# A change to a kernel

A Trainium2 kernel in Tile. Each change is traced through the code before it is run; then its result is given, and at the end why.

## The inputs

From the reference program:

~~~python
D_MODEL = 1024
BATCH = 1
SEQ = 512
DEPTH = 2
S5_WIDTH = D_MODEL // 2
S5_GROUP = 16
S5_GROUPS = S5_WIDTH // S5_GROUP
S5_STATE = 64
DT_MIN = 1e-3
DT_MAX = 1e-1
SB_WIDTH = D_MODEL - S5_WIDTH
SB_HEAD_DIM = 64
SB_HEADS = SB_WIDTH // SB_HEAD_DIM
SB_BLOCK = 128
EVEN_IN = S5_WIDTH + 3 * SB_WIDTH
CONV_WIDTH = D_MODEL
CONV_SIZE = 31
FFN_HIDDEN = 4 * D_MODEL
N_EVEN = (DEPTH + 1) // 2
N_ODD = DEPTH // 2
DEEPNORM_ALPHA = (2 * DEPTH) ** 0.25
DEEPNORM_BETA = (8 * DEPTH) ** -0.25
LN_EPS = 1e-5
kernel_name = "s5_stickbreak_conformer_deepnorm_hybrid"
~~~

The reference program's inputs, by name, type and shape:

~~~text
x: float32 [1, 512, 1024]
ln1_g: float32 [2, 1024]
ln1_b: float32 [2, 1024]
ln2_g: float32 [2, 1024]
ln2_b: float32 [2, 1024]
ffn_w1: float32 [2, 1024, 4096]
ffn_b1: float32 [2, 4096]
ffn_w2: float32 [2, 4096, 1024]
ffn_b2: float32 [2, 1024]
mix_w_in: float32 [1, 1024, 2048]
mix_b_in: float32 [1, 2048]
s5_lambda_re: float32 [1, 32, 64]
s5_lambda_im: float32 [1, 32, 64]
s5_log_dt: float32 [1, 32]
s5_b_re: float32 [1, 32, 64, 16]
s5_b_im: float32 [1, 32, 64, 16]
s5_c_re: float32 [1, 32, 16, 64]
s5_c_im: float32 [1, 32, 16, 64]
s5_d: float32 [1, 512]
s5_w_glu: float32 [1, 512, 1024]
s5_b_glu: float32 [1, 1024]
mix_w_out: float32 [1, 1024, 1024]
mix_b_out: float32 [1, 1024]
conv_w_pw1: float32 [1, 1024, 2048]
conv_b_pw1: float32 [1, 2048]
conv_w_dw: float32 [1, 31, 1024]
conv_b_dw: float32 [1, 1024]
conv_ln_g: float32 [1, 1024]
conv_ln_b: float32 [1, 1024]
conv_w_pw2: float32 [1, 1024, 1024]
conv_b_pw2: float32 [1, 1024]
~~~

## The kernel

This version passes the check below.

~~~python
import math
from contextlib import ExitStack
import concourse.bass as bass
import concourse.tile as tile
from concourse import mybir
from concourse.masks import make_identity
from concourse._compat import with_exitstack
F32 = mybir.dt.float32
F32R = mybir.dt.float32r
I32 = mybir.dt.int32
AF = mybir.ActivationFunctionType
ALU = mybir.AluOpType
PSUM = bass.MemoryType.PSUM
P = 128
T = 512
H = 256
D = 1024
KT = D // P
ALPHA = 4.0 ** 0.25
EPS = 1e-5
MAGIC = 12582912.0
LOG2E = 1.4426950408889634
LN2HI = 0.693359375
LN2LO = -2.12194440e-4
INV2PI = 0.15915494309189535
C1 = 6.28125
C2 = 0.0019350051879882812
C3 = 3.0199159819e-07
TWOPI = 6.2831850
GELU_C = 0.7978845608028654
GELU_A = 0.044715
CONV = 31
PE_TAPS = ((10,) * 6 + (12, 14), (10,) * 6 + (14, 14))
DBUFS = 6
SPLIT_TILES = 2
GLU_FIRST = True
FFN_BLOCKS = ((8, 8, 8, 8), (8, 8, 8, 4, 4))
LEAD = 5
MIX_BUFS = (3, 4, 1, 4, 3)
ORDER = "q0 s0 s1 q1 a0 s2 s3 q2 gelu a1 q3 a2 glu a3".split()
class Weights:
    def __init__(self, tc, ahead):
        self.tc, self.nc, self.ahead = tc, tc.nc, ahead
        self.slots, self.units, self.raw, self.urgent, self.fence = [], [], None, True, None
        self.done, self.got, self.chunk, self.ready = 0, 0, {}, {}
    def add_slots(self, pool, n):
        self.slots += [(pool, len(self.slots) + i) for i in range(n)]
    def prep_to(self, n):
        if self.urgent:
            with self.tc.high_priority():
                self._prep(n)
        else:
            self._prep(n)
    def _prep(self, n):
        nc = self.nc
        while self.done < min(n, len(self.units)):
            key, src, nk, ncol, off, width = self.units[self.done]
            if key not in self.chunk:
                raw = self.raw.tile([P, nk, width], F32, tag="raw", name=f"raw{self.done}", bufs=2)
                nc.sync.dma_start(raw, src)
                self.chunk[key] = raw
            raw = self.chunk[key][:, :, off : off + ncol]
            pool, s = self.slots[self.done % len(self.slots)]
            hi = pool.tile([P, nk, ncol], F32R, tag=f"whi{s}", name=f"whi{self.done}", bufs=1)
            lo = pool.tile([P, nk, ncol], F32R, tag=f"wlo{s}", name=f"wlo{self.done}", bufs=1)
            i0 = nc.scalar.copy(hi, raw).ins
            i1 = nc.vector.tensor_sub(lo, raw, hi.bitcast(F32)).ins
            if self.fence:
                self.tc.add_manual_dep(i0, self.fence[0], NOSYNC, reason="behind the layer norm")
                self.tc.add_manual_dep(i1, self.fence[1], NOSYNC, reason="behind the layer norm")
            self.ready[self.done] = (hi, lo)
            self.done += 1
    def next(self):
        self.prep_to(self.got + 1 + self.ahead)
        r = self.ready.pop(self.got)
        self.got += 1
        return r
def units_of(name, w, k0, nk, cols, width):
    ncol = 1024 // nk
    out = []
    for c in cols:
        base = c // width * width
        src = w[k0 * P : (k0 + nk) * P, base : base + width].rearrange("(k p) n -> p k n", p=P)
        out.append(((name, k0, base), src, nk, ncol, c - base, width))
    return out
SET = {AF.Sin: "trig_and_small", AF.Exp: "natural_log_exp_and_others", AF.Ln: "natural_log_exp_and_others",
       AF.Tanh: "sigmoid_and_others", AF.Sigmoid: "sigmoid_and_others", AF.Silu: "silu_and_others",
       AF.Abs_reciprocal_sqrt: "abs_reciprocal_sqrt_and_small"}
NOSYNC = mybir.DependencyInfo(mybir.DependencyClass.NoSync, mybir.DependencyReason.DATA)
class Act:
    def __init__(self, tc):
        self.tc, self.nc, self.cur, self.load, self.run = tc, tc.nc, None, None, []
    def __call__(self, out, in_, func, **kw):
        want = SET.get(func)
        if want is None:
            return self.nc.scalar.activation(out, in_, func, **kw).ins
        if want != self.cur:
            load = self.nc.scalar.preload_act_table_set(want).ins
            for name in self.run:
                self.tc.add_manual_dep(load, name, NOSYNC, reason="table set")
            self.cur, self.load, self.run = want, load, []
        ins = self.nc.scalar.activation(out, in_, func, **kw).ins
        self.tc.add_manual_dep(ins, self.load.name, NOSYNC, reason="table set")
        self.run.append(ins.name)
@with_exitstack
def kernel_body(ctx: ExitStack, tc: tile.TileContext, a: dict, out: bass.AP):
    nc = tc.nc
    act = Act(tc)
    V, S, G, PE = nc.vector, nc.scalar, nc.gpsimd, nc.tensor
    cst = ctx.enter_context(tc.tile_pool(name="cst", bufs=1))
    pgp = ctx.enter_context(tc.tile_pool(name="pgp", bufs=1))
    def const(shape, name, dt=F32):
        return cst.tile(shape, dt, tag=name, name=name)
    def page(name, dt=F32R):
        return pgp.tile([P, T], dt, tag="pg", name=name, bufs=24)
    X = [const([P, T], f"X{j}") for j in range(KT)]
    ident = const([P, P], "ident")
    make_identity(nc, ident)
    cf = const([P, P], "cf")
    ones = const([P, P], "ones")
    negs = const([P, P], "negs", F32R)
    tri = const([P, P], "tri", F32R)
    V.memset(ones, 1.0 / D)
    V.memset(cf, -1.0)
    V.tensor_copy(negs, cf)
    G.affine_select(cf, cf, pattern=[[-1, P]], compare_op=ALU.is_ge, fill=0.0, base=0, channel_multiplier=1)
    V.tensor_copy(tri, cf)
    cb = const([P, 2], "cb")
    V.memset(cb[:, 0:1], EPS)
    V.memset(cb[:, 1:2], math.pi / 2)
    eps_c, hpi_c = cb[:, 0:1], cb[:, 1:2]
    vecs = ["s5_b_glu", "mix_b_out", "ln1_g", "ln1_b", "ln2_g", "ln2_b", "ffn_b1", "ffn_b2",
            "conv_b_pw1", "conv_b_dw", "conv_ln_g", "conv_ln_b", "conv_b_pw2"]
    vrow, nrow = {}, 0
    for n in vecs:
        vrow[n] = nrow
        nrow += a[n].shape[0] * a[n].shape[1] // P
    PV = const([P, nrow], "PV")
    bq8 = const([P, 4], "bq8")
    PB = const([P, 16], "PB")
    def pv(n, i):
        if n == "mix_b_in":
            return PB[:, i : i + 1]
        return PV[:, vrow[n] + i : vrow[n] + i + 1]
    def split(hi, lo, src, eng=None):
        S.copy(hi, src)
        (eng or V).tensor_sub(lo, src, hi.bitcast(F32))
    def gemm(ps, w, ksl, xs, c0, c1, start=True, stop=True):
        hi, lo = w
        n = len(xs)
        for k in range(n):
            xh, xl = xs[k]
            for i, (u, v) in enumerate(((hi, xh), (hi, xl), (lo, xh))):
                PE.matmul(ps[:, c0:c1], u[:, k, ksl], v[:, c0:c1],
                          start=start and k == 0 and i == 0, stop=stop and k == n - 1 and i == 2)
    wpool = ctx.enter_context(tc.tile_pool(name="mw", bufs=1))
    mix = ExitStack()
    mps = mix.enter_context(tc.tile_pool(name="mps", bufs=2, space=PSUM))
    att = mix.enter_context(tc.tile_pool(name="att", bufs=2))
    s5 = mix.enter_context(tc.tile_pool(name="s5", bufs=1))
    w_in, w_glu, w_out = a["mix_w_in"][0], a["s5_w_glu"][0], a["mix_w_out"][0]
    units = units_of("u", w_in, 0, 8, range(0, 512, 128), 128)
    for o in ORDER:
        if o[0] == "q":
            for s in range(1, 4):
                units += units_of("qkv", w_in, 0, 8, [512 * s + 128 * int(o[1])], 128)
        elif o == "glu":
            for j in range(2):
                units += units_of("glu", w_glu, 0, 4, [256 * j], 256)
                units += units_of("glu", w_glu, 0, 4, [512 + 256 * j], 256)
    units += units_of("mo", w_out, 0, 4, range(0, D, 256), 256)
    def psum(tag, name, bufs):
        return mps.tile([P, T], F32, tag=tag, name=name, bufs=bufs)
    def mm(name):
        return psum("mm", name, MIX_BUFS[0])
    def zz(name):
        return psum("z", name, MIX_BUFS[1])
    def s5ps(name):
        return psum("z", name, MIX_BUFS[1])
    nat = s5.tile([96, P], F32, tag="nat", name="nat")
    V.memset(nat, 0.0)
    brow = s5.tile([16, P], F32, tag="brow", name="brow")
    S.dma_start(nat[0:16, :], a["s5_lambda_re"][0].rearrange("(r g) n -> r (g n)", g=2))
    S.dma_start(nat[16:32, :], a["s5_lambda_im"][0].rearrange("(r g) n -> r (g n)", g=2))
    nsm = s5.tile([96, 34], F32, tag="nsm", name="nsm")
    S.dma_start(nsm[32:48, 0:2], a["s5_log_dt"][0].rearrange("(r g) -> r g", g=2))
    S.dma_start(nsm[64:80, 0:32], a["s5_d"][0].rearrange("(r f) -> r f", f=32))
    S.dma_start(brow, a["mix_b_in"].rearrange("a (r f) -> (a r) f", f=P))
    V.tensor_copy(nat[32:48].rearrange("r (g n) -> r g n", g=2), nsm[32:48, 0:2].unsqueeze(2).broadcast_to([16, 2, 64]))
    V.tensor_copy(nat[64:80].rearrange("r (t f) -> r t f", t=4), nsm[64:80, 0:32].unsqueeze(1).broadcast_to([16, 4, 32]))
    xin = []
    with tc.high_priority():
        for j in range(KT):
            xt = att.tile([P, 4, P], F32, tag=("spt", "wt", "q", "k")[j % 4], name=f"xin{j}", bufs=(MIX_BUFS[3], MIX_BUFS[4], 2, 2)[j % 4])
            nc.sync.dma_start(xt, a["x"][0][:, P * j : P * (j + 1)].rearrange("(b p) f -> p b f", p=P))
            xin.append(xt)
    W = Weights(tc, 2)
    W.add_slots(wpool, 3)
    W.raw, W.units = s5, units
    W._prep(2)
    Braw = s5.tile([P, 2, 16, 16], F32, tag="Braw", name="Braw")
    Craw = [s5.tile([P, 4, P], F32, tag="sp", name=f"Craw{i}", bufs=6) for i in range(2)]
    for i, n in enumerate(("re", "im")):
        nc.sync.dma_start(Braw[:, i], a[f"s5_b_{n}"][0].rearrange("(r g) n q -> (g n) r q", g=2))
        csrc = a[f"s5_c_{n}"][0].rearrange("(i g) p n -> (g p) i n", i=4)
        for h in range(2):
            nc.sync.dma_start(Craw[i][:, :, h * 64 : (h + 1) * 64], csrc)
    rows = s5.tile([P, 2, P], F32, tag="sp", name="rows", bufs=6)
    V.memset(rows, 0.0)
    for n in vecs:
        src = a[n].rearrange("a (r f) -> (a r) f", f=P)
        r0, m = vrow[n], a[n].shape[0] * a[n].shape[1] // P
        done = 0
        while done < m:
            half, at = divmod(r0 + done, P)
            c = min(m - done, P - at)
            nc.sync.dma_start(rows[at : at + c, half, :], src[done : done + c])
            done += c
    parp = zz("parp")
    PE.transpose(parp[:, :96], nat, ident[:96, :96])
    PE.transpose(parp[:, 96:112], brow, ident[:16, :16])
    par = s5.tile([P, 96], F32, tag="par", name="par")
    V.tensor_copy(par, parp[:, :96])
    V.tensor_copy(PB, parp[:, 96:112])
    V.tensor_scalar(bq8, PB[:, 4:8], 0.125, None, op0=ALU.mult)
    xs = []
    for j in range(KT):
        ps = (mm if j % 2 else s5ps)(f"xT{j}")
        for b in range(4):
            last = PE.transpose(ps[:, b * P : (b + 1) * P], xin[j][:, b, :], ident).ins
        xh, xl = page(f"x0h{j}"), page(f"x0l{j}")
        split(xh, xl, ps)
        G.tensor_tensor(X[j], xh.bitcast(F32), xl.bitcast(F32), op=ALU.add)
        xs.append((xh, xl))
    Cd = s5.tile([P, 2, 16, 16], F32, tag="Cd", name="Cd")
    with tc.issue_after(last):
        for i in range(2):
            cp = zz(f"cp{i}")
            for b in range(4):
                PE.transpose(cp[:, b * P : (b + 1) * P], Craw[i][:, b, :], ident)
            cv = cp.rearrange("p (r g q) -> p r g q", g=2, q=16)
            for h in range(2):
                hp = slice(h * 64, h * 64 + 64)
                V.tensor_copy(Cd[hp, i], cv[hp, :, h, :])
    LR, LI, LDT, DD = par[:, 0:16], par[:, 16:32], par[:, 32:48], par[:, 64:80]
    cnt = [0]
    def small(w=16, dt=F32):
        cnt[0] += 1
        return s5.tile([P, w], dt, tag=f"sm{cnt[0]}", name=f"sm{cnt[0]}")
    def ts(o, x, s1, s2, op0, op1):
        V.tensor_scalar(o, x, s1, s2, op0=op0, op1=op1)
        return o
    def tt(o, x, y, op):
        V.tensor_tensor(o, x, y, op=op)
        return o
    def stt(o, x, s, y, op0, op1):
        V.scalar_tensor_tensor(o, x, s, y, op0=op0, op1=op1)
        return o
    def exps(x):
        xc = ts(small(), x, -87.0, 88.0, ALU.max, ALU.min)
        k = ts(small(), xc, LOG2E, MAGIC, ALU.mult, ALU.add)
        ts(k, k, MAGIC, None, ALU.subtract, ALU.bypass)
        r = stt(small(), k, -LN2HI, xc, ALU.mult, ALU.add)
        stt(r, k, -LN2LO, r, ALU.mult, ALU.add)
        s = ts(small(), r, 1.0 / math.factorial(8), None, ALU.mult, ALU.bypass)
        for n in range(7, 0, -1):
            stt(s, s, 1.0 / math.factorial(n), r, ALU.add, ALU.mult)
        ki = ts(small(16, I32), k, 127.0, 8388608.0, ALU.add, ALU.mult)
        p2 = ki.bitcast(F32)
        e = stt(small(), s, 1.0, p2, ALU.add, ALU.mult)
        m = tt(small(), s, p2, ALU.mult)
        em1 = stt(small(), p2, -1.0, m, ALU.add, ALU.add)
        return e, em1
    ts(LR, LR, -1e-4, None, ALU.min, ALU.bypass)
    dt, _ = exps(LDT)
    er, em1 = exps(tt(small(), LR, dt, ALU.mult))
    th = tt(small(), LI, dt, ALU.mult)
    kk = ts(small(), th, INV2PI, MAGIC, ALU.mult, ALU.add)
    ts(kk, kk, MAGIC, None, ALU.subtract, ALU.bypass)
    for c in (C1, C2, C3):
        stt(th, kk, -c, th, ALU.mult, ALU.add)
    sn, cs, ab = small(), small(), small()
    act(sn, th, AF.Sin, scale=0.5)
    act(ab, th, AF.Abs)
    act(cs, ab, AF.Sin, bias=hpi_c, scale=-0.5)
    t1 = tt(small(), er, sn, ALU.mult)
    mi = stt(small(), t1, 2.0, cs, ALU.mult, ALU.mult)
    tt(t1, t1, sn, ALU.mult)
    mr = stt(small(), t1, -2.0, em1, ALU.mult, ALU.add)
    d2, t2 = small(), small()
    tt(d2, LR, LR, ALU.mult)
    tt(t2, LI, LI, ALU.mult)
    tt(d2, d2, t2, ALU.add)
    V.reciprocal(d2, d2)
    cr, ci = small(), small()
    tt(cr, mr, LR, ALU.mult)
    tt(t2, mi, LI, ALU.mult)
    tt(cr, cr, t2, ALU.add)
    tt(cr, cr, d2, ALU.mult)
    tt(ci, mi, LR, ALU.mult)
    tt(t2, mr, LI, ALU.mult)
    tt(ci, ci, t2, ALU.subtract)
    tt(ci, ci, d2, ALU.mult)
    PW = s5.tile([P, 2, 5, 16], F32, tag="PW", name="PW")
    V.memset(PW[:, 0, 0, :], 1.0)
    V.memset(PW[:, 1, 0, :], 0.0)
    ts(PW[:, 0, 1, :], mr, 1.0, None, ALU.add, ALU.bypass)
    V.tensor_copy(PW[:, 1, 1, :], mi)
    def cmul(oR, oI, xR, xI, yR, yI, shape):
        m = [s5.tile(shape, F32, tag=f"cm{len(shape)}{i}", name="cm") for i in range(2)]
        tt(m[0], xR, yR, ALU.mult)
        tt(m[1], xI, yI, ALU.mult)
        oR(m[0], m[1])
        tt(m[0], xR, yI, ALU.mult)
        tt(m[1], xI, yR, ALU.mult)
        oI(m[0], m[1])
    def sub_to(o):
        return lambda x, y: tt(o, x, y, ALU.subtract)
    def add_to(o):
        return lambda x, y: tt(o, x, y, ALU.add)
    for k in (2, 3, 4):
        h = 1 if k < 4 else 2
        cmul(sub_to(PW[:, 0, k, :]), add_to(PW[:, 1, k, :]), PW[:, 0, k - h, :], PW[:, 1, k - h, :],
             PW[:, 0, h, :], PW[:, 1, h, :], [P, 16])
    EE = s5.tile([P, 2, 4, 16], F32, tag="EE", name="EE")
    crb, cib = cr.unsqueeze(1).broadcast_to([P, 4, 16]), ci.unsqueeze(1).broadcast_to([P, 4, 16])
    def rev(o, op):
        def f(x, y):
            for k in range(4):
                tt(o[:, 3 - k, :], x[:, k, :], y[:, k, :], op)
        return f
    cmul(rev(EE[:, 0], ALU.subtract), rev(EE[:, 1], ALU.add), PW[:, 0, 0:4, :], PW[:, 1, 0:4, :], crb, cib, [P, 4, 16])
    r4, u4, uh, ul = small(), small(), small(), small()
    tt(r4, er, er, ALU.mult)
    tt(r4, r4, r4, ALU.mult)
    ts(u4, th, 4.0 * INV2PI, None, ALU.mult, ALU.bypass)
    ts(kk, u4, MAGIC, MAGIC, ALU.add, ALU.subtract)
    tt(u4, u4, kk, ALU.subtract)
    ts(uh, u4, 4096.0, MAGIC, ALU.mult, ALU.add)
    ts(uh, uh, MAGIC, 1.0 / 4096.0, ALU.subtract, ALU.mult)
    tt(ul, u4, uh, ALU.subtract)
    cii = s5.tile([P, P], I32, tag="cii", name="cii")
    G.iota(cii, pattern=[[1, P]], base=0, channel_multiplier=0)
    cix = s5.tile([P, P], F32, tag="cix", name="cix")
    V.tensor_copy(cix, cii)
    def q4(x, q):
        return x[:, 4 * q : 4 * q + 4]
    def spage(name, tag="sp", bufs=6):
        return s5.tile([P, 4, P], F32, tag=tag, name=name, bufs=bufs)
    tabs = []
    for q in range(4):
        fa, fb, fr = spage(f"fa{q}"), spage(f"fb{q}"), spage(f"fr{q}")
        cb4 = cix.unsqueeze(1).broadcast_to([P, 4, P])
        V.tensor_tensor(fa, cb4, q4(uh, q).unsqueeze(2).broadcast_to([P, 4, P]), op=ALU.mult)
        V.tensor_tensor(fb, cb4, q4(ul, q).unsqueeze(2).broadcast_to([P, 4, P]), op=ALU.mult)
        ts(fr, fa, MAGIC, MAGIC, ALU.add, ALU.subtract)
        V.tensor_tensor(fa, fa, fr, op=ALU.subtract)
        V.tensor_tensor(fa, fa, fb, op=ALU.add)
        ts(fr, fa, MAGIC, MAGIC, ALU.add, ALU.subtract)
        V.tensor_tensor(fa, fa, fr, op=ALU.subtract)
        tc_, ts_ = spage(f"tc{q}", "tabc", 4), spage(f"ts{q}", "tabs", 4)
        act(ts_, fa, AF.Sin, scale=TWOPI)
        act(fb, fa, AF.Abs)
        act(tc_, fb, AF.Sin, bias=hpi_c, scale=-TWOPI)
        tabs.append((tc_, ts_))
    Gx = s5.tile([P, 2, 4, 4, 2, 16], F32, tag="Gx", name="Gx")
    Cx = s5.tile([P, 2, 4, 5, 2, 16], F32, tag="Cx", name="Cx")
    Tx = s5.tile([P, 4, P], F32, tag="Tx", name="Tx")
    Sx = s5.tile([P, 2, 4, P], F32, tag="Sx", name="Sx")
    for t_ in (Gx, Cx, Tx, Sx):
        V.memset(t_, 0.0)
    U = s5.tile([P, 16, P], F32, tag="U", name="U")
    vv = []
    def halves(o, op, neg=False):
        def f(x, y):
            for h in range(2):
                hp = slice(h * 64, h * 64 + 64)
                dst = o[hp, :, :, h, :]
                if neg:
                    stt(dst, x[hp], -1.0, y[hp], ALU.mult, op)
                else:
                    tt(dst, x[hp], y[hp], op)
        return f
    def s5_quarter(q):
        bR, bI = (q4(Braw[:, i], q).unsqueeze(2).broadcast_to([P, 4, 4, 16]) for i in range(2))
        eR, eI = (EE[:, i, :, 4 * q : 4 * q + 4].rearrange("p t r -> p r t").unsqueeze(3).broadcast_to([P, 4, 4, 16])
                  for i in range(2))
        cmul(halves(Gx[:, 0], ALU.subtract), halves(Gx[:, 1], ALU.add), eR, eI, bR, bI, [P, 4, 4, 16])
        cR, cI = (q4(Cd[:, i], q).unsqueeze(2).broadcast_to([P, 4, 5, 16]) for i in range(2))
        pR, pI = (PW[:, i, :, 4 * q : 4 * q + 4].rearrange("p t r -> p r t").unsqueeze(3).broadcast_to([P, 4, 5, 16])
                  for i in range(2))
        cmul(halves(Cx[:, 0], ALU.subtract), halves(Cx[:, 1], ALU.subtract, True), pR, pI, cR, cI, [P, 4, 5, 16])
        gt = []
        for i in range(2):
            gp = s5ps(f"gp{q}{i}")
            for r in range(4):
                PE.transpose(gp[:, r * P : (r + 1) * P], Gx[:, i, r].rearrange("p t g q -> p (t g q)"), ident)
            g_ = spage(f"gt{q}{i}", f"gt{i}", 1)
            S.copy(g_, gp.rearrange("p (r c) -> p r c", r=4))
            gt.append(g_)
        tp = s5ps(f"tp{q}")
        for r in range(4):
            for t in range(4):
                for i in range(2):
                    PE.matmul(tp[32 * t : 32 * t + 32, r * P + 32 * t : (r + 1) * P],
                              Gx[:, i, r, 3].rearrange("p g q -> p (g q)"),
                              Cx[:, i, r, 0 : 4 - t].rearrange("p t g q -> p (t g q)"),
                              start=i == 0, stop=i == 1, tile_position=(0, 32 * t))
        tpv = tp.rearrange("p (r c) -> p r c", r=4)
        for t in range(4):
            pp = slice(32 * t, 32 * t + 32)
            V.tensor_copy(Tx[pp, :, 32 * t :], tpv[pp, :, 32 * t :])
        co, si = tabs[q]
        vR, vI = s5ps(f"vR{q}"), s5ps(f"vI{q}")
        for r in range(4):
            PE.matmul(vR[:, r * P : (r + 1) * P], gt[0][:, r], U[:, 4 * q + r], start=True, stop=True)
        for r in range(4):
            PE.matmul(vI[:, r * P : (r + 1) * P], gt[1][:, r], U[:, 4 * q + r], start=True, stop=True)
        vRv, vIv = (x.rearrange("p (r c) -> p r c", r=4) for x in (vR, vI))
        m1, m2, m3, m4 = (spage(f"m{k}{q}") for k in range(4))
        tt(m1, vRv, co, ALU.mult)
        tt(m4, vRv, si, ALU.mult)
        tt(m2, vIv, si, ALU.mult)
        tt(m3, vIv, co, ALU.mult)
        G.tensor_tensor(m1, m1, m2, op=ALU.add)
        G.tensor_tensor(m3, m3, m4, op=ALU.subtract)
        for r in range(4):
            rb = r4[:, 4 * q + r : 4 * q + r + 1].broadcast_to([P, P])
            V.tensor_tensor_scan(m2[:, r], rb, m1[:, r], 0.0, op0=ALU.mult, op1=ALU.add)
            V.tensor_tensor_scan(m4[:, r], rb, m3[:, r], 0.0, op0=ALU.mult, op1=ALU.add)
        n1, n2 = spage(f"n1{q}"), spage(f"n2{q}")
        tt(m1, m2, co, ALU.mult)
        G.tensor_tensor(n1, m4, si, op=ALU.mult)
        tt(m3, m4, co, ALU.mult)
        G.tensor_tensor(n2, m2, si, op=ALU.mult)
        tt(Sx[:, 0, :, 1:], m1[:, :, : P - 1], n1[:, :, : P - 1], ALU.subtract)
        tt(Sx[:, 1, :, 1:], m3[:, :, : P - 1], n2[:, :, : P - 1], ALU.add)
        yp = s5ps(f"yp{q}")
        for r in range(4):
            o = yp[:, r * P : (r + 1) * P]
            PE.matmul(o, Tx[:, r], U[:, 4 * q + r], start=True, stop=False)
            for i in range(2):
                PE.matmul(o, Cx[:, i, r, 1:5].rearrange("p t g q -> p (t g q)"), Sx[:, i, r], start=False, stop=i == 1)
        for r in range(4):
            stt(U[:, 4 * q + r], U[:, 4 * q + r], DD[:, 4 * q + r : 4 * q + r + 1], yp[:, r * P : (r + 1) * P], ALU.mult, ALU.add)
        vv.append(U[:, 4 * q : 4 * q + 4])
    def in_proj(tile_i, name):
        w = W.next()
        ps = mm(name)
        gemm(ps, w, slice(0, P), xs, 0, T)
        return ps, pv("mix_b_in", tile_i)
    u0 = mm("u0")
    gemm(u0, W.next(), slice(0, P), xs, 0, T)
    Ud = [tc.dram_tile([P, T], F32, name=f"Ud{j}") for j in range(4)]
    for j in range(4):
        ps, b = in_proj(j, f"u{j}") if j else (u0, pv("mix_b_in", 0))
        up = att.tile([P, T], F32, tag="wt", name=f"ue{j}", bufs=MIX_BUFS[4])
        act(up.rearrange("p (t c) -> p c t", t=4), ps.rearrange("p (c t) -> p c t", t=4), AF.Identity, bias=b)
        nc.sync.dma_start(Ud[j], up)
        for t in range(4):
            nc.sync.dma_start(U[32 * t : 32 * t + 32, 4 * j : 4 * j + 4, :],
                              Ud[j].rearrange("(r f) (t c) -> t f r c", r=4, t=4)[t])
    pvp = zz("pvp")
    for i in range(2):
        PE.transpose(pvp[:, i * P : (i + 1) * P], rows[:, i, :], ident)
    V.tensor_copy(PV, pvp[:, :nrow])
    def qkv(p):
        r = []
        for s, n in enumerate("qkv"):
            ps, b = in_proj(4 + 4 * s + p, f"{n}{p}")
            t_ = att.tile([P, T], F32, tag=n, name=f"{n}{p}")
            if s == 0:
                act(t_, ps, AF.Identity, bias=bq8[:, p : p + 1], scale=0.125)
            else:
                act(t_, ps, AF.Identity, bias=b)
            r.append(t_)
        return r
    cat = [None] * KT
    def attention(p, q_, k_, v_):
        vps = zz(f"vt{p}")
        for b in range(4):
            PE.transpose(vps[:, b * P : (b + 1) * P], v_[:, b * P : (b + 1) * P], ident)
        vt = att.tile([P, 4, P], F32, tag="vt", name=f"vt{p}")
        V.tensor_copy(vt, vps.rearrange("p (b c) -> p b c", b=4))
        av = psum("av", f"av{p}", MIX_BUFS[2])
        for h in range(2):
            R = slice(64 * h, 64 * h + 64)
            sps = {}
            for kb in range(3, -1, -1):
                N, c0, nm = T - P * kb, P * kb, f"{p}{h}{kb}"
                z = zz(f"z{nm}")
                PE.matmul(z[:, :N], k_[R, c0 : c0 + P], q_[R, c0:], start=True, stop=True)
                sp = att.tile([P, T], F32, tag="spt", name=f"sp{nm}", bufs=MIX_BUFS[3])[:, :N]
                act(sp, z[:, :N], AF.Abs)
                act(sp, sp, AF.Exp, scale=-1.0)
                act(sp, sp, AF.Ln, bias=1.0)
                stt(sp, z[:, :N], 0.0, sp, ALU.max, ALU.add)
                G.affine_select(sp[:, :P], sp[:, :P], pattern=[[1, P]], compare_op=ALU.is_gt, fill=0.0,
                                base=0, channel_multiplier=-1)
                hi = att.tile([P, N], F32R, tag=f"sh{kb}", name=f"sh{nm}", bufs=1)
                lo = att.tile([P, N], F32R, tag=f"sl{kb}", name=f"sl{nm}", bufs=1)
                V.tensor_copy(hi, sp)
                V.tensor_sub(lo, sp, hi.bitcast(F32))
                sps[kb] = (hi, lo)
                for k2 in range(3, kb - 1, -1):
                    for i in range(2):
                        PE.matmul(z[:, P * (k2 - kb) : N], tri if k2 == kb else negs, sps[k2][i],
                                  start=False, stop=k2 == kb and i == 1, skip_group_check=True)
                w_ = att.tile([P, T], F32, tag="wt", name=f"w{nm}", bufs=MIX_BUFS[4])[:, :N]
                act(w_, z[:, :N], AF.Exp)
                G.affine_select(w_[:, :P], w_[:, :P], pattern=[[1, P]], compare_op=ALU.is_gt, fill=0.0,
                                base=0, channel_multiplier=-1)
                PE.matmul(av[R, c0:], vt[:, kb, R], w_, start=kb == 3, stop=kb == 0, skip_group_check=True)
        ch, cl = page(f"ch{p}"), page(f"cl{p}")
        split(ch, cl, av)
        cat[4 + p] = (ch, cl)
    ys = []
    def gelu():
        Yd = [tc.dram_tile([P, T], F32, name=f"Yd{j}") for j in range(4)]
        for q in range(4):
            g1 = spage(f"g1{q}")
            act(g1, vv[q], AF.Square)
            ts(g1, g1, GELU_A, 1.0, ALU.mult, ALU.add)
            tt(g1, g1, vv[q], ALU.mult)
            act(g1, g1, AF.Tanh, scale=GELU_C)
            stt(g1, g1, 1.0, vv[q], ALU.add, ALU.mult)
            for t in range(4):
                nc.sync.dma_start(Yd[q].rearrange("(r f) (t c) -> t f r c", r=4, t=4)[t], g1[32 * t : 32 * t + 32])
            yf = att.tile([P, T], F32, tag="wt", name=f"yf{q}", bufs=MIX_BUFS[4])
            nc.sync.dma_start(yf, Yd[q])
            yh, yl = page(f"yh{q}"), page(f"yl{q}")
            act(yh, yf, AF.Copy, scale=0.5)
            stt(yl, yf, 0.5, yh.bitcast(F32), ALU.mult, ALU.subtract)
            ys.append((yh, yl))
    def glu():
        for j in range(2):
            wv, wg = W.next(), W.next()
            for i in range(2):
                m, sl = 2 * j + i, slice(i * P, (i + 1) * P)
                pg_, pv_ = mm(f"gg{m}"), mm(f"gv{m}")
                gemm(pg_, wg, sl, ys, 0, T)
                gemm(pv_, wv, sl, ys, 0, T)
                sg = spage(f"sg{m}").rearrange("p r c -> p (r c)")
                act(sg, pg_, AF.Sigmoid, bias=pv("s5_b_glu", 4 + m))
                o = spage(f"go{m}").rearrange("p r c -> p (r c)")
                stt(sg, pv_, pv("s5_b_glu", m), sg, ALU.add, ALU.mult)
                V.tensor_copy(o.rearrange("p (c t) -> p t c", t=4), sg.rearrange("p (t c) -> p t c", t=4))
                ch, cl = page(f"gh{m}"), page(f"gl{m}")
                split(ch, cl, o)
                cat[m] = (ch, cl)
    hq = {}
    for o in ORDER:
        if o[0] == "q":
            hq[o[1]] = qkv(int(o[1]))
        elif o[0] == "a":
            attention(int(o[1]), *hq[o[1]])
        elif o[0] == "s":
            s5_quarter(int(o[1]))
        elif o == "gelu":
            gelu()
        else:
            glu()
    def accum(nps, xk, name, ncol, first=True, cols=((0, T),)):
        nj = ncol // P
        ws = []
        for c0, c1 in cols:
            for j in range(KT):
                if len(ws) <= j // nj:
                    ws.append(W.next())
                ps = nps(f"ac{name}{c0}{j}")
                gemm(ps, ws[j // nj], slice((j % nj) * P, (j % nj + 1) * P), xk, c0, c1)
                x = X[j][:, c0:c1]
                if first:
                    stt(x, x, ALPHA, ps[:, c0:c1], ALU.mult, ALU.add)
                else:
                    tt(x, x, ps[:, c0:c1], ALU.add)
    accum(mm, cat[0:4], "mo", 256)
    mix.close()
    wp2 = ctx.enter_context(tc.tile_pool(name="w2", bufs=1))
    hid = ctx.enter_context(tc.tile_pool(name="hid", bufs=1))
    nps_ = ctx.enter_context(tc.tile_pool(name="nps", bufs=6, space=PSUM))
    sps_ = ctx.enter_context(tc.tile_pool(name="stp", bufs=2, space=PSUM))
    HALVES = ((0, H), (H, T))
    PAD = CONV - 1
    def nps(name):
        return nps_.tile([P, T], F32, tag="n", name=name)
    def stp(name):
        return sps_.tile([P, T], F32, tag="st", name=name)
    def hpage(name, dt=F32R, w=T):
        return hid.tile([P, PAD + T + 2], dt, tag="hid", name=name, bufs=16)[:, :w]
    def tmp(name, dt=F32):
        return hid.tile([P, T], dt, tag="tmp", name=name, bufs=8)
    def new_x(name):
        return [(page(f"{name}h{j}"), page(f"{name}l{j}")) for j in range(KT)]
    units = units_of("mo", w_out, 4, 4, range(0, D, 256), 512)
    for layer in range(2):
        if layer:
            for j in range(0, D, 128):
                units += units_of("pw1", a["conv_w_pw1"][0], 0, 8, [j], 256)
                units += units_of("pw1", a["conv_w_pw1"][0], 0, 8, [D + j], 256)
            units += units_of("pw2", a["conv_w_pw2"][0], 0, 8, range(0, D, 128), 256)
        k0 = 0
        for nb in FFN_BLOCKS[layer]:
            units += units_of(f"f1{layer}", a["ffn_w1"][layer], 0, 8, range(k0 * P, (k0 + nb) * P, 128), 256)
            if layer == 0:
                units += units_of("f20", a["ffn_w2"][0], k0, nb, range(0, D, 1024 // nb), 256 if nb == 8 else 512)
            else:
                for c in (0, 512):
                    for k in range(k0, k0 + nb, 2):
                        units += units_of("f21", a["ffn_w2"][1], k, 2, [c], 512)
            k0 += nb
    W.add_slots(wp2, 5)
    W.raw, W.urgent, W.ahead = wp2, False, 5
    W.units += units
    class LN:
        def __init__(self, name):
            self.n, self.s = name, {}
        def add(self, j, ys, c0, c1):
            if j == 1:
                self.s[c0] = tmp(f"s{self.n}{c0}")[:, c0:c1]
            if j:
                G.tensor_tensor(self.s[c0], ys[0][:, c0:c1] if j == 1 else self.s[c0], ys[j][:, c0:c1], op=ALU.add)
        def colmean(self, src, c0, c1, nm):
            ps = stp(f"{nm}p{self.n}{c0}")[:, c0:c1]
            PE.matmul(ps, ones, src, start=True, stop=True)
            return ps
        def norm(self, ys, c0, c1):
            mu = self.colmean(self.s[c0], c0, c1, "m")
            q = None
            for j, y in enumerate(ys):
                tt(y[:, c0:c1], y[:, c0:c1], mu, ALU.subtract)
                sq = tmp(f"sq{self.n}{c0}{j}")[:, c0:c1]
                act(sq, y[:, c0:c1], AF.Square)
                if q is not None:
                    (G if j < 5 else V).tensor_tensor(q, q, sq, op=ALU.add)
                q = q if q is not None else sq
            var = self.colmean(q, c0, c1, "v")
            r, t_ = tmp(f"r{self.n}{c0}")[:, c0:c1], tmp(f"t{self.n}{c0}")[:, c0:c1]
            rsqrt(r, t_, var)
            return r
    def rsqrt(r, t_, var):
        act(r, var, AF.Abs_reciprocal_sqrt, bias=eps_c)
        stt(t_, var, EPS, r, ALU.add, ALU.mult)
        tt(t_, t_, r, ALU.mult)
        stt(r, t_, -3.0, r, ALU.add, ALU.mult)
    def ln_to_x(ln, c0, c1, g, b, xs):
        r = ln.norm(X, c0, c1)
        for j in range(KT):
            y, (xh, xl) = X[j][:, c0:c1], (t_[:, c0:c1] for t_ in xs[j])
            stt(y, y, pv(g[0], g[1] + j), r, ALU.mult, ALU.mult)
            bj = pv(b[0], b[1] + j)
            la = act(xh, y, AF.Identity, bias=bj)
            lv = V.scalar_tensor_tensor(xl, y, bj, xh.bitcast(F32), op0=ALU.add, op1=ALU.subtract).ins
        W.fence = (la.name, lv.name)
    def res_bias(name, b, nxt):
        o = const([P, KT], name)
        stt(o, PV[:, vrow[b[0]] + b[1] : vrow[b[0]] + b[1] + KT], ALPHA,
            PV[:, vrow[nxt[0]] + nxt[1] : vrow[nxt[0]] + nxt[1] + KT], ALU.mult, ALU.add)
        return o
    def tail(nps, xk, ln, bias):
        n = len(xk)
        nj = KT // n
        ws = [W.next() for _ in range(n)]
        for c0, c1 in HALVES:
            for j in range(KT):
                ps = nps(f"tl{ln.n}{c0}{j}")
                gemm(ps, ws[j // nj], slice((j % nj) * P, (j % nj + 1) * P), xk, c0, c1)
                if bias is None:
                    tt(X[j][:, c0:c1], ps[:, c0:c1], X[j][:, c0:c1], ALU.add)
                else:
                    stt(X[j][:, c0:c1], ps[:, c0:c1], bias[:, j : j + 1], X[j][:, c0:c1], ALU.add, ALU.add)
                ln.add(j, X, c0, c1)
            yield c0, c1
    def lead(n, xs, name):
        held = [(W.next(), nps(f"{name}{i}")) for i in range(n)]
        for c0, c1 in HALVES:
            for w, ps in held:
                gemm(ps, w, slice(0, P), xs, c0, c1)
        W.fence = None
        return [ps for _, ps in held]
    def ffn1(layer, bi, k0, nb, xs, fps):
        first = lead(LEAD, xs, f"fl{layer}") if k0 == 0 else []
        hs = []
        for i in range(nb):
            m = k0 + i
            if i < len(first):
                ps = first[i]
            else:
                ps = fps(f"f{layer}{m}")
                gemm(ps, W.next(), slice(0, P), xs, 0, T)
            r = tmp(f"fr{layer}{m}")
            act(r, ps, AF.Relu, bias=pv("ffn_b1", 32 * layer + m))
            tt(r, r, r, ALU.mult)
            pg_ = page if (i < 4) == (bi % 2 == 0) else hpage
            hh, hl = pg_(f"hh{layer}{m}"), pg_(f"hl{layer}{m}")
            split(hh, hl, r)
            hs.append((hh, hl))
        return hs
    rb = [const([P, KT], "rb0"), res_bias("rb1", ("ln1_b", 0), ("ffn_b2", 0)), res_bias("rb2", ("ln2_b", 0), ("conv_b_pw2", 0))]
    for n in ("ln1_g", "ln2_g", "conv_ln_g"):
        c = PV[:, vrow[n] : vrow[n] + a[n].shape[0] * KT]
        ts(c, c, -0.5, None, ALU.mult, ALU.bypass)
    V.tensor_copy(rb[0], PV[:, vrow["mix_b_out"] : vrow["mix_b_out"] + KT])
    ln, xs = LN("a"), None
    for c0, c1 in tail(nps, cat[4:8], ln, rb[0]):
        xs = xs or new_x("x1")
        ln_to_x(ln, c0, c1, ("ln1_g", 0), ("ln1_b", 0), xs)
    k0 = 0
    for bi, nb in enumerate(FFN_BLOCKS[0]):
        hs = ffn1(0, bi, k0, nb, xs, nps)
        if bi < len(FFN_BLOCKS[0]) - 1:
            accum(nps, hs, f"f0{bi}", 1024 // nb, bi == 0)
        k0 += nb
    ln, xs = LN("b"), None
    for c0, c1 in tail(nps, hs, ln, rb[1]):
        xs = xs or new_x("x2")
        ln_to_x(ln, c0, c1, ("ln2_g", 0), ("ln2_b", 0), xs)
    wdw = hid.tile([P, KT, CONV], F32, tag="wdw", name="wdw")
    for f in range(2):
        wn = tmp(f"wn{f}")[:CONV]
        nc.sync.dma_start(wn, a["conv_w_dw"][0][:, f * T : (f + 1) * T])
        ps = stp(f"wd{f}")
        for i in range(4):
            PE.transpose(ps[:, i * 32 : i * 32 + CONV], wn[:, i * P : (i + 1) * P], ident[:CONV, :CONV])
        V.tensor_copy(wdw[:, 4 * f : 4 * f + 4, :], ps[:, :P].rearrange("p (i t) -> p i t", t=32)[:, :, :CONV])
    wdh = hid.tile([P, KT, CONV], F32R, tag="wdh", name="wdh")
    wdl = hid.tile([P, KT, CONV], F32, tag="wdl", name="wdl")
    V.tensor_copy(wdh, wdw)
    V.tensor_sub(wdl, wdw, wdh.bitcast(F32))
    acc = [None] * KT
    hps = [None] * KT
    cps = [None] * KT
    first = lead(4, xs, "pl")
    def glu_tile(j, c0=0, c1=T):
        if c0 == 0:
            if j < 2:
                ps[j] = first[2 * j : 2 * j + 2]
            else:
                ws[j], ps[j] = (W.next(), W.next()), (nps(f"pv{j}"), nps(f"pg{j}"))
            hps[j] = hpage(f"hp{j}", F32, PAD + T), hpage(f"hph{j}", F32R, PAD + T), hpage(f"hpl{j}", F32R, PAD + T)
        vps, gps = ps[j]
        if j >= 2:
            gemm(vps, ws[j][0], slice(0, P), xs, c0, c1)
            gemm(gps, ws[j][1], slice(0, P), xs, c0, c1)
        sg = tmp(f"csg{j}{c0}")
        act(sg[:, c0:c1], gps[:, c0:c1], AF.Sigmoid, bias=pv("conv_b_pw1", 8 + j))
        hp, hh, hl = hps[j]
        p0 = PAD + c0 if c0 else 0
        if c0 == 0:
            V.memset(hp[:, :PAD], 0.0)
        stt(hp[:, PAD + c0 : PAD + c1], vps[:, c0:c1], pv("conv_b_pw1", j), sg[:, c0:c1], ALU.add, ALU.mult)
        split(hh[:, p0 : PAD + c1], hl[:, p0 : PAD + c1], hp[:, p0 : PAD + c1])
    def taps_pe(j, c0=0, c1=T):
        _, hh, hl = hps[j]
        if c0 == 0:
            cps[j] = nps(f"cv{j}")
        n = PE_TAPS[c0 > 0][j]
        for t in range(n):
            dh = hid.tile([P, P], F32R, tag="dh", name=f"dh{j}{t}", bufs=DBUFS)
            dl = hid.tile([P, P], F32R, tag="dl", name=f"dl{j}{t}", bufs=DBUFS)
            act(dh, ident, AF.Copy, scale=wdh.bitcast(F32)[:, j, t : t + 1])
            act(dl, ident, AF.Copy, scale=wdl[:, j, t : t + 1])
            for i, (u, v) in enumerate(((dh, hh), (dh, hl), (dl, hh))):
                PE.matmul(cps[j][:, c0:c1], u, v[:, t + c0 : t + c1], start=t == 0 and i == 0, stop=t == n - 1 and i == 2)
    def taps_dve(j, c0=0, c1=T):
        hp = hps[j][0]
        if c0 == 0:
            acc[j] = page(f"cy{j}", F32), hpage(f"cz{j}", F32)
        y, z = (x[:, c0:c1] for x in acc[j])
        t = CONV - 1
        act(y, hp[:, t + c0 : t + c1], AF.Identity, bias=pv("conv_b_dw", j), scale=wdw[:, j, t : t + 1])
        t = CONV - 2
        act(z, hp[:, t + c0 : t + c1], AF.Copy, scale=wdw[:, j, t : t + 1])
        for i, t in enumerate(range(CONV - 3, PE_TAPS[c0 > 0][j] - 1, -1)):
            o = (y, z)[i % 2]
            stt(o, hp[:, t + c0 : t + c1], wdw[:, j, t : t + 1], o, ALU.mult, ALU.add)
        tt(y, y, z, ALU.add)
        tt(y, y, cps[j][:, c0:c1], ALU.add)
    ln = LN("c")
    n = KT - SPLIT_TILES
    cs_, ws, ps = None, [None] * KT, [None] * KT
    glu_tile(0)
    glu_tile(1)
    taps_pe(0)
    for j in range(n):
        if j + 2 < KT:
            glu_tile(j + 2, 0, T if j + 2 < n else H)
        if j + 1 < n:
            taps_pe(j + 1)
        taps_dve(j)
        for c0, c1 in HALVES:
            ln.add(j, [x and x[0] for x in acc], c0, c1)
    for c0, c1 in HALVES:
        for j in range(n, KT):
            taps_pe(j, c0, c1)
        for j in range(n, KT):
            taps_dve(j, c0, c1)
            ln.add(j, [x and x[0] for x in acc], c0, c1)
        if c0 == 0 and GLU_FIRST:
            for j in range(n, KT):
                glu_tile(j, H, T)
        ys = [x[0] for x in acc]
        r = ln.norm(ys, c0, c1)
        if c0 == 0 and not GLU_FIRST:
            for j in range(n, KT):
                glu_tile(j, H, T)
        cs_ = cs_ or new_x("cs")
        for j in range(KT):
            y = ys[j][:, c0:c1]
            tt(y, y, r, ALU.mult)
            act(y, y, AF.Silu, bias=pv("conv_ln_b", j), scale=pv("conv_ln_g", j))
            split(cs_[j][0][:, c0:c1], cs_[j][1][:, c0:c1], y)
    for j in range(KT):
        act(X[j], X[j], AF.Identity, bias=rb[2][:, j : j + 1], scale=ALPHA)
    ln, xs = LN("d"), None
    for c0, c1 in tail(nps, cs_, ln, None):
        xs = xs or new_x("x3")
        ln_to_x(ln, c0, c1, ("ln1_g", 8), ("ln1_b", 8), xs)
    XT = [None] * KT
    def residual():
        for j in range(KT):
            G.tensor_tensor(X[j], xs[j][0].bitcast(F32), xs[j][1].bitcast(F32), op=ALU.add)
            act(X[j], X[j], AF.Identity, bias=pv("ffn_b2", 8 + j), scale=ALPHA)
        for f in range(2):
            pss = [nps(f"xt{b}{f}") for b in range(4)]
            for b in range(4):
                for i in range(4):
                    PE.transpose(pss[b][:, i * P : (i + 1) * P], X[4 * f + i][:, b * P : (b + 1) * P], ident)
            for b in range(4):
                XT[2 * b + f] = X[4 * f + b]
                S.copy(X[4 * f + b], pss[b])
    def ffn2_tok(ps, hs, b, ws, f):
        nk = len(hs)
        for k in range(nk):
            hh, hl = (t_[:, b * P : (b + 1) * P] for t_ in hs[k])
            wh, wl = (t_[:, k % 2, :] for t_ in ws[k // 2])
            for i, (u, v) in enumerate(((hh, wh), (hl, wh), (hh, wl))):
                PE.matmul(ps, u, v, start=k == 0 and i == 0, stop=k == nk - 1 and i == 2)
    k0 = 0
    for bi, nb in enumerate(FFN_BLOCKS[1]):
        hs = ffn1(1, bi, k0, nb, xs, stp)
        if bi == 0:
            residual()
        if bi < len(FFN_BLOCKS[1]) - 1:
            for f in range(2):
                pss = [nps(f"g{bi}{f}{b}") for b in range(4)]
                for k in range(0, nb, 2):
                    wh, wl = W.next()
                    for b in range(4):
                        for kk in range(2):
                            hh, hl = (t_[:, b * P : (b + 1) * P] for t_ in hs[k + kk])
                            for i, (u, v) in enumerate(((hh, wh), (hl, wh), (hh, wl))):
                                PE.matmul(pss[b], u, v[:, kk, :], start=k + kk == 0 and i == 0,
                                          stop=k + kk == nb - 1 and i == 2)
                for b in range(4):
                    tt(XT[2 * b + f], XT[2 * b + f], pss[b], ALU.add)
        k0 += nb
    gb = []
    for i, n in enumerate(("ln2_g", "ln2_b")):
        for f in range(2):
            t_ = page(f"gb{i}{f}", F32)
            nc.sync.dma_start(t_, a[n][1:2, f * T : (f + 1) * T].broadcast_to([P, T]))
            gb.append(t_)
    ws = [[W.next() for _ in range(2)] for _ in range(2)]
    for b in range(4):
        st = hid.tile([P, 2, 6], F32, tag="bst", name=f"bst{b}", bufs=2)
        mv = hid.tile([P, 4], F32, tag="bmv", name=f"bmv{b}", bufs=2)
        for f in range(2):
            ps = nps(f"h{b}{f}")
            ffn2_tok(ps, hs, b, ws[f], f)
            tt(XT[2 * b + f], XT[2 * b + f], ps, ALU.add)
            V.bn_stats(st[:, f, :], XT[2 * b + f])
        V.bn_aggr(mv[:, 0:2], st)
        r, t_ = mv[:, 2:3], mv[:, 3:4]
        rsqrt(r, t_, mv[:, 1:2])
        ts(r, r, -0.5, None, ALU.mult, ALU.bypass)
        for f in range(2):
            y = XT[2 * b + f]
            ts(y, y, mv[:, 0:1], r, ALU.subtract, ALU.mult)
            tt(y, y, gb[f], ALU.mult)
            (G if f else V).tensor_tensor(y, y, gb[2 + f], op=ALU.add)
            nc.sync.dma_start(out[0][b * P : (b + 1) * P, T * f : T * (f + 1)], y)
_INS = ["x", "ln1_g", "ln1_b", "ln2_g", "ln2_b", "ffn_w1", "ffn_b1", "ffn_w2", "ffn_b2", "mix_w_in", "mix_b_in",
        "s5_lambda_re", "s5_lambda_im", "s5_log_dt", "s5_b_re", "s5_b_im", "s5_c_re", "s5_c_im", "s5_d", "s5_w_glu",
        "s5_b_glu", "mix_w_out", "mix_b_out", "conv_w_pw1", "conv_b_pw1", "conv_w_dw", "conv_b_dw", "conv_ln_g",
        "conv_ln_b", "conv_w_pw2", "conv_b_pw2"]
def kernel(**inputs):
    import numpy as _np
    import concourse.bacc as _bacc
    import concourse.tile as _tile
    from concourse import mybir as _mybir
    from concourse.bass_utils import run_bass_kernel_spmd as _run
    nc = _bacc.Bacc("TRN2", target_bir_lowering=False, num_devices=1)
    arrays, args = {}, {}
    for name in _INS:
        v = _np.ascontiguousarray(inputs[name])
        arrays[f"in_{name}_dram"] = v
        args[name] = nc.dram_tensor(f"in_{name}_dram", v.shape, _mybir.dt.from_np(v.dtype), kind="ExternalInput").ap()
    o = nc.dram_tensor("out_0_dram", (1, 512, 1024), _mybir.dt.float32, kind="ExternalOutput").ap()
    with _tile.TileContext(nc) as tc:
        kernel_body(tc, args, o)
    r = _run(nc, [arrays], core_ids=[0])
    return r.results[0]["out_0_dram"]
~~~

## The check

Each version is built for the chip and then run in the instruction-level simulator with its race detector on. The run must end, and the outputs must be finite and agree with the reference within bounds. A version can fail by a data race, a semaphore race, a deadlock, NaN or inf, wrong values, a read of memory that it has not written, or a refusal by the build. The simulator fills memory that was never written with NaN and refuses most reads of bytes that still belong to an earlier tile. Tile gives a tile its slot at its first write; tiles of one tag take their slots in the order in which the code first writes them, while other ready work may be reordered; a deadlock over slots is found when the kernel is built.

## Change 1, to the kernel above

~~~diff
--- before.py
+++ after.py
@@ -36,6 +36,7 @@
 GLU_FIRST = True
 FFN_BLOCKS = ((8, 8, 8, 8), (8, 8, 8, 4, 4))
 LEAD = 5
+ATT = "sB0 sC sA0 wB0 wA0 sB1 wC wB1 sA1 wA1"
 MIX_BUFS = (3, 4, 1, 4, 3)
 ORDER = "q0 s0 s1 q1 a0 s2 s3 q2 gelu a1 q3 a2 glu a3".split()
 class Weights:
@@ -483,34 +484,48 @@
         vt = att.tile([P, 4, P], F32, tag="vt", name=f"vt{p}")
         V.tensor_copy(vt, vps.rearrange("p (b c) -> p b c", b=4))
         av = psum("av", f"av{p}", MIX_BUFS[2])
-        for h in range(2):
-            R = slice(64 * h, 64 * h + 64)
-            sps = {}
-            for kb in range(3, -1, -1):
-                N, c0, nm = T - P * kb, P * kb, f"{p}{h}{kb}"
-                z = zz(f"z{nm}")
-                PE.matmul(z[:, :N], k_[R, c0 : c0 + P], q_[R, c0:], start=True, stop=True)
-                sp = att.tile([P, T], F32, tag="spt", name=f"sp{nm}", bufs=MIX_BUFS[3])[:, :N]
-                act(sp, z[:, :N], AF.Abs)
-                act(sp, sp, AF.Exp, scale=-1.0)
-                act(sp, sp, AF.Ln, bias=1.0)
-                stt(sp, z[:, :N], 0.0, sp, ALU.max, ALU.add)
-                G.affine_select(sp[:, :P], sp[:, :P], pattern=[[1, P]], compare_op=ALU.is_gt, fill=0.0,
-                                base=0, channel_multiplier=-1)
-                hi = att.tile([P, N], F32R, tag=f"sh{kb}", name=f"sh{nm}", bufs=1)
-                lo = att.tile([P, N], F32R, tag=f"sl{kb}", name=f"sl{nm}", bufs=1)
-                V.tensor_copy(hi, sp)
-                V.tensor_sub(lo, sp, hi.bitcast(F32))
-                sps[kb] = (hi, lo)
+        groups = {"B0": ((0, 1, 0), (0, 3, 384)), "C": ((0, 2, 0), (1, 2, 256)), "A0": ((0, 0, 0),),
+                  "B1": ((1, 1, 0), (1, 3, 384)), "A1": ((1, 0, 0),)}
+        at = {(h, kb): (g, o) for g, bl in groups.items() for h, kb, o in bl}
+        diag = {"A": slice(0, 1), "B": slice(0, 4, 3), "C": slice(0, 4, 2)}
+        zs, sps = {}, {}
+        def mask(x, g):
+            x = x.rearrange("p (b c) -> p b c", c=P)[:, diag[g[0]], :]
+            G.affine_select(x, x, pattern=[[0, x.shape[1]], [1, P]], compare_op=ALU.is_gt, fill=0.0,
+                            base=0, channel_multiplier=-1)
+        def scores(g):
+            z = zs[g] = zz(f"z{p}{g}")
+            for h, kb, o in groups[g]:
+                R = slice(64 * h, 64 * h + 64)
+                PE.matmul(z[:, o : o + T - P * kb], k_[R, P * kb : P * kb + P], q_[R, P * kb :], start=True, stop=True)
+            sp = att.tile([P, T], F32, tag="spt", name=f"sp{p}{g}", bufs=MIX_BUFS[3])
+            act(sp, z, AF.Abs)
+            act(sp, sp, AF.Exp, scale=-1.0)
+            act(sp, sp, AF.Ln, bias=1.0)
+            stt(sp, z, 0.0, sp, ALU.max, ALU.add)
+            mask(sp, g)
+            hi = att.tile([P, T], F32R, tag=f"sh{g[0]}", name=f"sh{p}{g}", bufs=1)
+            lo = att.tile([P, T], F32R, tag=f"sl{g[0]}", name=f"sl{p}{g}", bufs=1)
+            V.tensor_copy(hi, sp)
+            V.tensor_sub(lo, sp, hi.bitcast(F32))
+            sps[g] = (hi, lo)
+        def weigh(g):
+            for h, kb, o in groups[g]:
                 for k2 in range(3, kb - 1, -1):
+                    g2, o2 = at[h, k2]
+                    n = T - P * k2
                     for i in range(2):
-                        PE.matmul(z[:, P * (k2 - kb) : N], tri if k2 == kb else negs, sps[k2][i],
-                                  start=False, stop=k2 == kb and i == 1, skip_group_check=True)
-                w_ = att.tile([P, T], F32, tag="wt", name=f"w{nm}", bufs=MIX_BUFS[4])[:, :N]
-                act(w_, z[:, :N], AF.Exp)
-                G.affine_select(w_[:, :P], w_[:, :P], pattern=[[1, P]], compare_op=ALU.is_gt, fill=0.0,
-                                base=0, channel_multiplier=-1)
-                PE.matmul(av[R, c0:], vt[:, kb, R], w_, start=kb == 3, stop=kb == 0, skip_group_check=True)
+                        PE.matmul(zs[g][:, o + P * (k2 - kb) : o + P * (k2 - kb) + n], tri if k2 == kb else negs,
+                                  sps[g2][i][:, o2 : o2 + n], start=False, stop=k2 == kb and i == 1, skip_group_check=True)
+            w_ = att.tile([P, T], F32, tag="wt", name=f"w{p}{g}", bufs=MIX_BUFS[4])
+            act(w_, zs[g], AF.Exp)
+            mask(w_, g)
+            for h, kb, o in groups[g]:
+                R = slice(64 * h, 64 * h + 64)
+                PE.matmul(av[R, P * kb :], vt[:, kb, R], w_[:, o : o + T - P * kb], start=kb == 3, stop=kb == 0,
+                          skip_group_check=True)
+        for x in ATT.split():
+            (scores if x[0] == "s" else weigh)(x[1:])
         ch, cl = page(f"ch{p}"), page(f"cl{p}")
         split(ch, cl, av)
         cat[4 + p] = (ch, cl)
~~~

### Trace

1. The diff, hunk by hunk.
- Hunk 1 adds `ATT`, the order of ten calls: sB0 sC sA0 wB0 wA0 sB1 wC wB1 sA1 wA1.
- Hunk 2, `groups`, `at`, `diag`: eight (head, key block) pairs are packed into five [P, 512] PSUM tiles of tag `z` (4 slots).
- `mask`: one `affine_select` over a stepped view of 128-column blocks.
- `scores`: up to two `start=True` matmuls into one `z`, full-width activations on `sp` (tag `spt`, 4 slots), new tags `shA/B/C`, `slA/B/C` of [P, 512] with `bufs=1`.
- `weigh`: `start=False` matmuls onto `zs[g]`, `w_` (tag `wt`, 3 slots), and the matmuls into `av` (1 slot) in a new order.

2. Are all columns of `z` written before the full-width read? The width is `T - P * kb`. B: kb=1 at 0 gives 0:384, kb=3 at 384 gives 384:512. C: kb=2 gives 0:256 and 256:512. A: 0:512. Every tile is covered, so `act(sp, z, AF.Abs)` reads written bytes, and `sp`, `hi`, `lo`, `w_` are written whole.

3. Does `mask` hit the diagonal blocks? B: `slice(0, 4, 3)` picks blocks 0 and 3, columns 0 and 384. C: `slice(0, 4, 2)` picks 0 and 256. A: block 0. These equal the offsets in `groups`. The pattern `[[0, n], [1, P]]` with `channel_multiplier=-1` yields column minus partition in each block, the old condition. The operand is SBUF, which GpSimd may use, and the step lies along the free dimension.

4. Does each `sps[g2]` exist, with its slot intact, when `weigh` reads it?
- wB0: (0,1) needs B0 at 384, C at 0, B0 at 0; (0,3) needs B0.
- wA0: B0, C, B0, A0.
- sB1 then takes `shB`; the last reader of B0 is wA0, written earlier in the code.
- wC: (1,2) needs (1,3) in B1, made just before. (0,2) needs k2=3, `at[0, 3]` = ("B0", 384), so `sps["B0"]` is read in wC, after sB1.
The third line is therefore wrong: wA0 is not the last reader of B0's `hi` and `lo`.

5. Correction, followed through. `hi = att.tile([P, T], F32R, tag=f"sh{g[0]}", ..., bufs=1)` gives B0 and B1 the same tag `shB`, one slot; likewise `slB`. B1's `V.tensor_copy(hi, sp)` needs the slot, which is released only after all accessors of `sh{p}B0`. These include the wC matmuls for (0,2), k2=3: `zs["C"][:, 128:256] += negs x sps["B0"][i][:, 384:512]`. Is that a cycle? Those matmuls need `zs["C"]`, the reads of it in sC (Abs and `stt`), and B0's `hi` and `lo`. None of these depends on sB1. They come first in wC, ahead of the (1,2) matmuls that need B1. Tile may reorder ready work, so the (0,2) matmuls can run, release `shB` and `slB`, and B1's copy follows. No cycle arises from this slot alone.

6. Do the `z` slots close a cycle? Order of first writes: `vt{p}`, zB0, zC, zA0, zB1, zA1, four slots. `vt{p}` is freed by its copy, so zB0, zC, zA0 fit. zB1 takes the fourth slot, or B0's after the Exp in wB0. zA1 waits for B0 or A0, both freed by wB0 and wA0, which need nothing from sB1 or sA1. For `wt`: w B0, A0, C, B1, A1, each freed by its `av` matmuls. `shA` for A1 waits on wA0 only. The table-set edges do not bind, since Exp and Ln share `natural_log_exp_and_others` and Abs has no set. With step 5 the build finds a schedule.

7. Do the written-bits survive two `start=True` matmuls in one bank? A [128, 512] fp32 tile is one 2 KiB bank. The Trainium skill, "PSUM — Partial Sum Buffer", states that a `first_mm` matmul clears the bits over the whole bank on the quadrants it writes and sets them only on its own columns, and that a later matmul without the flag overwrites where the bit is clear. In sB0: the first matmul sets bits on 0:384. The second, `start=True` on 384:512 over all 128 partitions, clears the bank and sets 384:512 only. The data on 0:384 stays, so `sp` is right.

8. wB0 by hand, pair (0,1), o=0. k2=3, i=0: columns 256:384, bits clear, so the product overwrites the score; i=1 adds. k2=2, i=0: columns 128:384, overwrite on 128:256, add on 256:384. k2=1: columns 0:384, overwrite on 0:128. The term q·k is lost on all of 0:384, and `act(w_, zs[g], AF.Exp)` gives exp(-sum of softplus) in place of exp(z - sum). Pair (0,3) on 384:512 keeps its bits and is right. The same loss hits (0,2) in C and (1,1) in B1. The old code had one `start=True` per `z`, so the sum was kept. The exponent is at most zero, so values are finite and wrong.

9. `av` order. Head 0: wB0 writes kb=1 first, `start=False`, on 128:512; then kb=3 has `start=True`, which clears the bits on partitions 0:64 and overwrites 384:512. wA0, kb=0, on 0:512 then overwrites 0:384, dropping kb=1's share there, and kb=1's share on 384:512 is already gone. Head 1: wC writes kb=2 on 256:512, wB1 kb=1, then kb=3 with `start=True`, then kb=0 overwrites 0:384. Shares of kb=1 and kb=2 are lost. A second certain source of wrong values.

10. Can the first `start=False` write to `av` add onto NaN? It adds where an earlier bit is set, onto whatever the bank holds. On p=0 the bank may be unwritten. Those columns are later overwritten: 384:512 by kb=3, 0:384 by kb=0 with cleared bits. The final `av` is finite and written whole before `split(ch, cl, av)`. A complaint at that first write depends on the simulator's starting bit state, and the Trainium skill does not say what that is.

11. Row tiles in one bank. In sC, the two matmuls contract over partitions 0:64 (h=0) and 64:128 (h=1), different row tiles, both writing zC on all 128 partitions. The Trainium skill, "PSUM — Partial Sum Buffer", says different row tiles must not access one bank at the same time and that software has to synchronise them. Tile gives two TensorE instructions queue order only, which does not suffice across row tiles. They are adjacent in the loop `for h, kb, o in groups[g]`, both ready once `q_`, `k_` and the slot are ready, on disjoint columns, with no wait between. In B0 and B1 both matmuls share one `R`. The old code gave each such matmul its own `z`. This is a PSUM bank conflict in the second call of attention 0.

12. Space. Old `sh`/`sl`: (512+384+256+128) x 4 B x 2 = 10240 B per partition. New: 3 x 2048 x 2 = 12288 B. Growth is 2048 B; the total is not formed. A build refusal is possible but not shown. The `stop=True` on the second scores matmul and `skip_group_check=True` on the accumulating ones keep the group use as before.

13. Weighing. Wrong values (steps 8 and 9) are certain if the run reaches its end, but they show only at the comparison. The unordered pair of row-tile writes into zC (step 11) occurs during the run, at sC of attention 0, on every schedule, and a bank conflict is among the things the race detector reports; it is met before any output exists. The slot of `shB` (step 5) needs reordering but forms no cycle. The forecast is a data race at the two score matmuls of group C, with wrong values as the outcome should the detector let that pair pass.

Verdict before the run: it fails with a data race (chance of passing: 2 in 100).

### Result

The version was refused by the build.

~~~text
ValueError: Not enough space for pool "s5" with 75.84375 kb per partition, max_allocated=0 in MemoryType.SB. There was 74.3125 kb per partition left
  Pool allocated at kernel.py:161
  line 916, in kernel: kernel_body(tc, args, o)
~~~

## Trying a fix

Pool "s5" needs 75.84375 kb per partition and 74.3125 kb is left: 1.53125 kb short. "att", opened before it, grew. The four old widths of `sh` and `sl`, 512+384+256+128 floats, took 10 kb; three tags of [P, T] take 12 kb. The growing line is `"C": ((0, 2, 0), (1, 2, 256))`, which makes `shC` and `slC` 512 wide. A repair must return at least 1.53125 kb. One C of 256 columns per head returns the whole 2 kb and also removes step 11's row-tile pair and step 5's late read of B0. Shrinking another pool would leave those. Steps 8 and 9 need mending too: one `start=True` per bank of scores, and kb=3 first, kb=0 last in `av`.

~~~diff
--- before.py
+++ after.py
@@ -37,5 +37,5 @@
 FFN_BLOCKS = ((8, 8, 8, 8), (8, 8, 8, 4, 4))
 LEAD = 5
-ATT = "sB0 sC sA0 wB0 wA0 sB1 wC wB1 sA1 wA1"
+ATT = "sB0 sC0 sA0 wB0 wC0 wA0 sB1 sC1 sA1 wB1 wC1 wA1"
 MIX_BUFS = (3, 4, 1, 4, 3)
 ORDER = "q0 s0 s1 q1 a0 s2 s3 q2 gelu a1 q3 a2 glu a3".split()
@@ -485,8 +485,9 @@
         V.tensor_copy(vt, vps.rearrange("p (b c) -> p b c", b=4))
         av = psum("av", f"av{p}", MIX_BUFS[2])
-        groups = {"B0": ((0, 1, 0), (0, 3, 384)), "C": ((0, 2, 0), (1, 2, 256)), "A0": ((0, 0, 0),),
-                  "B1": ((1, 1, 0), (1, 3, 384)), "A1": ((1, 0, 0),)}
+        groups = {"B0": ((0, 3, 384), (0, 1, 0)), "C0": ((0, 2, 0),), "A0": ((0, 0, 0),),
+                  "B1": ((1, 3, 384), (1, 1, 0)), "C1": ((1, 2, 0),), "A1": ((1, 0, 0),)}
+        wide = {"A": T, "B": T, "C": 2 * P}
         at = {(h, kb): (g, o) for g, bl in groups.items() for h, kb, o in bl}
-        diag = {"A": slice(0, 1), "B": slice(0, 4, 3), "C": slice(0, 4, 2)}
+        diag = {"A": slice(0, 1), "B": slice(0, 4, 3), "C": slice(0, 1)}
         zs, sps = {}, {}
         def mask(x, g):
@@ -495,9 +496,11 @@
                             base=0, channel_multiplier=-1)
         def scores(g):
-            z = zs[g] = zz(f"z{p}{g}")
+            N = wide[g[0]]
+            z = zs[g] = zz(f"z{p}{g}")[:, :N]
             for h, kb, o in groups[g]:
                 R = slice(64 * h, 64 * h + 64)
-                PE.matmul(z[:, o : o + T - P * kb], k_[R, P * kb : P * kb + P], q_[R, P * kb :], start=True, stop=True)
-            sp = att.tile([P, T], F32, tag="spt", name=f"sp{p}{g}", bufs=MIX_BUFS[3])
+                PE.matmul(z[:, o : o + T - P * kb], k_[R, P * kb : P * kb + P], q_[R, P * kb :],
+                          start=kb != 1, stop=True, skip_group_check=kb == 1)
+            sp = att.tile([P, T], F32, tag="spt", name=f"sp{p}{g}", bufs=MIX_BUFS[3])[:, :N]
             act(sp, z, AF.Abs)
             act(sp, sp, AF.Exp, scale=-1.0)
@@ -505,6 +508,6 @@
             stt(sp, z, 0.0, sp, ALU.max, ALU.add)
             mask(sp, g)
-            hi = att.tile([P, T], F32R, tag=f"sh{g[0]}", name=f"sh{p}{g}", bufs=1)
-            lo = att.tile([P, T], F32R, tag=f"sl{g[0]}", name=f"sl{p}{g}", bufs=1)
+            hi = att.tile([P, N], F32R, tag=f"sh{g[0]}", name=f"sh{p}{g}", bufs=1)
+            lo = att.tile([P, N], F32R, tag=f"sl{g[0]}", name=f"sl{p}{g}", bufs=1)
             V.tensor_copy(hi, sp)
             V.tensor_sub(lo, sp, hi.bitcast(F32))
@@ -518,5 +521,5 @@
                         PE.matmul(zs[g][:, o + P * (k2 - kb) : o + P * (k2 - kb) + n], tri if k2 == kb else negs,
                                   sps[g2][i][:, o2 : o2 + n], start=False, stop=k2 == kb and i == 1, skip_group_check=True)
-            w_ = att.tile([P, T], F32, tag="wt", name=f"w{p}{g}", bufs=MIX_BUFS[4])
+            w_ = att.tile([P, T], F32, tag="wt", name=f"w{p}{g}", bufs=MIX_BUFS[4])[:, :wide[g[0]]]
             act(w_, zs[g], AF.Exp)
             mask(w_, g)
~~~

The `sh` and `sl` tags return to 10 kb, so 76.3125 kb should be left for the 75.84375 kb of "s5". In each B tile, kb=3 clears the bank once and kb=1 then overwrites clear columns, so later sums keep their scores. In the written order at most three score tiles are live in four `z` slots, and each `sh` slot is freed by earlier code. The remaining risk is queue order between B's disjoint score matmuls and the stepped mask; both look sound. Chance of passing: 84 in 100.

The patched version passed the check.

The run confirms that the pools fit and that the patched version, which was not run on a chip, gives right values. The patch cures the fault. It gives up the pairing of heads in C, so six groups replace five, and head 1's start before head 0's last `weigh`. B's two score matmuls still rely on queue order. The flag hunks were not tested alone.

## Why change 1 failed

Pools open at the same time share one partition's space, so growth in `att` is refused at `s5`, a later pool that the change left as it was. The message gives the space left at `s5`; that `att` took the missing part follows from the tile widths in the diff. Before the change the old `sh` and `sl` widths left a margin of 480 B, the 2048 B of growth less the shortfall. The faults of steps 8, 9 and 11 were never reached unpatched.

On a chip. The build refuses this version, so no program exists and nothing reaches a chip.

The trace in hindsight. Step 12 counted the growth correctly, then stopped: "the total is not formed. A build refusal is possible but not shown." It left the margin unchecked.

The printed code allows the sum, with small tiles padded to 32 B. `cst` takes about 20000 B, `pgp` 24 x 2048 = 49152 B, `mw` 3 x 2 x 4096 = 24576 B, `att` 43008 B after the change, and `s5` 77664 B. The total is about 214400 B. The Trainium skill, "SBUF — State Buffer", gives about 208 KiB usable, 212992 B. Before the change the total was about 212352 B, just under.

Step 13 then ranked two run-time faults and ignored that a refusal by the build precedes both. Step 6's "the build finds a schedule" was not tested by this version: the refusal reports space only. The last sentence of step 12, that the group use stays as before, is false: steps 7 and 9 show a second `start=True` in one `z` bank and a first write to `av` with `start=False`. Step 13's claim that the race detector reports a bank conflict between two matmuls has no support in the printed code or the message. The patched version removes that pair, so its pass does not settle the claim.

To carry over. When a change widens a tile, adds a tag or raises `bufs` in an SBUF pool, add up in bytes all pools open at the same time against the usable space of about 208 KiB per partition, even for a growth of 2 KiB. The refusal can name a later pool that the change never touched, and it comes before any run-time fault.
